# A change to a kernel

A Trainium2 kernel in raw Bass. Each change is traced through the code before it is run; then its result is given, and at the end why.

## The inputs

From the reference program:

~~~python
D_MODEL = 2048
BATCH = 1
SEQ = 256
DEPTH = 2
DEC_BATCH = 8
DEC_SEQ = 1
PAST_LEN = 256
PAGE_SIZE = 128
N_EVEN = (DEPTH + 1) // 2
N_ODD = DEPTH // 2
BLOCK = 128
SB_HEADS = 8
SB_HEAD_DIM = D_MODEL // 16
SB_W = SB_HEADS * SB_HEAD_DIM
SB_BIAS_INIT = -6.0
RET_HEADS = 8
RET_DK = D_MODEL // 16
RET_DV = 2 * RET_DK
RET_QK_W = RET_HEADS * RET_DK
RET_V_W = RET_HEADS * RET_DV
RET_ROPE_BASE = 10000.0
AB_IN = 3 * SB_W + 2 * RET_QK_W + 2 * RET_V_W
AB_OUT = SB_W + RET_V_W
SSM_EXPAND = 2
SSM_D_INNER = SSM_EXPAND * D_MODEL
SSM_HEAD_DIM = 64
SSM_HEADS = SSM_D_INNER // SSM_HEAD_DIM
SSM_GROUPS = 8
SSM_HPG = SSM_HEADS // SSM_GROUPS
SSM_D_STATE = 128
SSM_CONV = 4
SSM_CONV_DIM = SSM_D_INNER + 2 * SSM_GROUPS * SSM_D_STATE
SSM_IN = SSM_D_INNER + SSM_CONV_DIM + SSM_HEADS
D_FF = 11 * D_MODEL // 4
FFN_CONV = 3
LN_EPS = 1e-5
NORM_EPS = 1e-5
DN_ALPHA = (2 * DEPTH) ** 0.25
DN_BETA = (8 * DEPTH) ** -0.25
~~~

The reference program's inputs, by name, type and shape:

~~~text
x_prompt: float32 [1, 256, 2048]
x_sample: float32 [8, 1, 2048]
cache_k: float32 [1, 20, 128, 8, 128]
cache_v: float32 [1, 20, 128, 8, 128]
page_table: int32 [8, 2]
state_ret: float32 [1, 8, 8, 128, 256]
state_ssm: float32 [1, 8, 64, 64, 128]
state_ssm_conv: float32 [1, 8, 3, 6144]
state_ffn_conv: float32 [2, 8, 2, 11264]
ln1_g: float32 [2, 2048]
ln1_b: float32 [2, 2048]
ln2_g: float32 [2, 2048]
ln2_b: float32 [2, 2048]
w_in_ab: float32 [1, 2048, 9216]
w_out_ab: float32 [1, 3072, 2048]
sb_bias: float32 [1, 8]
w_in_ssd: float32 [1, 2048, 10304]
conv_w_ssd: float32 [1, 4, 6144]
conv_b_ssd: float32 [1, 6144]
dt_bias: float32 [1, 64]
a_log: float32 [1, 64]
d_skip: float32 [1, 64]
norm_w_ssd: float32 [1, 4096]
w_out_ssd: float32 [1, 4096, 2048]
w_up: float32 [2, 2048, 11264]
conv_w_ffn: float32 [2, 3, 11264]
conv_b_ffn: float32 [2, 11264]
w_down: float32 [2, 5632, 2048]
~~~

## The kernel

This version passes the check below. Parts that the changes do not touch are left out, as marked.

~~~python
from contextlib import ExitStack
import math
import numpy as np
import concourse.bass as bass
from concourse import mybir
F32 = mybir.dt.float32
F32R = mybir.dt.float32r
I32 = mybir.dt.int32
ALU = mybir.AluOpType
ACT = mybir.ActivationFunctionType
AX = mybir.AxisListType
P = 128
D = 2048
SEQ = 256
NB = 8
T = SEQ + NB
KT = D // P
# ... lines 18 to 38 left out
CK = 4
CN = 4
CW = CK * CN * P
WARM = 12
NRAW = 6
NHI = 4
XB = KT // CK
LOOK = 2
# ... lines 47 to 76 left out
def plan():
    phases = [
        Phase("ab", 1, 18, 4, False), Phase("out_ab", 2, 2, 6, True),
# ... lines 80 to 86 left out
    for ph in phases:
# ... lines 88 to 91 left out
        for _ in range(ph.iters):
# ... lines 93 to 106 left out
PHASES, ORDER, CHUNKS, USES, RAW_PREV, HI_PREV = plan()
# ... lines 108 to 221 left out
def param_layout():
    at = 0
    for name, width in (("lng", 4 * KT), ("lnb", 4 * KT), ("sbias", H), ("sbrow", 2), ("fcw", DEPTH * 3 * 2 * FT),
                        ("fcb", DEPTH * 2 * FT), ("scw", 4 * CT), ("scb", CT), ("dskip", XST),
                        ("normw", XST), ("dtb", 1), ("alog", 1)):
        PARAM[name] = (at, at + width)
        at += width
    return at
PARAM_W = param_layout()
OUT_SHAPES = {
    "y": (P, KT, T), "kv": (P, 2 * H, T), "retp": (P, H, 256), "rets": (NB, P, H * 256),
    "ssmp": (P, XST, P), "ssms": (4 * G, P, 1024),
    "sconv": (P, CT, 11), "sconv_old": (P, CT, 2, NB), "fconv": (DEPTH, P, 2 * FT, 10),
    "fconv_old": (DEPTH, P, 2 * FT, NB),
}
SIGNALS = (
# ... lines 238 to 245 stand in the diff
    "reads_zero", "qd_zero", "qd_set", "rs_y", "ysr_in", "rn_sq", "rn_half", "rn_inv", "rn_a",
    "sb_na", "sb_e", "sb_L", "sb_lf", "sb_m", "sb_arg", "sb_cap", "sb_w",
    "zq_zero", "zq_set", "page_used", "pg_a", "pg_d", "pg_turn", "wt_in", "wz_zero", "wz_set", "yrow_in",
    "yrow_turn", "ya_in", "gr_gated",
    "dt_raw", "dt_a", "dt_c", "cum_out", "cd_out", "cd_in", "sel_in", "sel_r", "decay_in0", "decay_in1",
    "state_in0", "state_in1", "state_in2", "state_out0", "state_out1", "state_out2", "state_aged", "state_new",
    "state_read", "spread", "ys_zero", "ys_copied", "ys_skip", "xdt_hi", "xdt_lo", "xdr_zero", "cz_zero", "cz_set",
    "head_gap", "head_e", "head_w", "pair_heads", "pair_y", "ssmp_out", "misc_full", "misc_free",
    "z_gated", "z_sq", "z_half", "z_inv", "z_normed",
)
def build(nc, d):
    ctx = ExitStack()
    def sb(name, shape, dt=F32):
        return ctx.enter_context(nc.sbuf_tensor(name, shape, dt))
    def sem(name):
        return ctx.enter_context(nc.semaphore(name))
    with ctx:
# ... lines 263 to 265 left out
        x_ = sb("x", [P, KT * T])
        xh = sb("xh", [P, KT, T], F32R)
        xl = sb("xl", [P, KT, T], F32R)
# ... lines 269 to 278 left out
        small = sb("small", [P, 8])
        dtraw = sb("dtraw", [NH, T])
        lsum = sb("lsum", [P, T])
        pages_sb = sb("pages", [1, NB * NPG], I32)
        x = x_[:, :].rearrange("p (t n) -> p t n", n=T)
        pt = pj[:, :].rearrange("p (t n) -> p t n", n=T)
        ident, ones = cons[:, 0:P], cons[:, P:2 * P]
        eps_col, one_col = small[:, 0:1], small[:, 1:2]
        def par_of(name):
            return par[:, PARAM[name][0]:PARAM[name][1]]
        lng = par_of("lng").rearrange("p (l t) -> p l t", t=KT)
        lnb = par_of("lnb").rearrange("p (l t) -> p l t", t=KT)
# ... lines 291 to 311 left out
        aux = [ctx.enter_context(nc.psum_tensor(f"aux{n}", [P, 512], F32)) for n in range(4)]
        raw_end, hi_end = raw[:, NRAW - 1, :], hi_plain[:, NHI - 1, :]
        raw_endr, hi_endr = lo[:, NRAW - 1, :], hi[:, NHI - 1, :]
        outer, reads, att, heads = aux
        ring = [carve(x_, 1024 * n, 1024)[0] for n in range(3)]
        unit = [v.rearrange("p (h e) -> p h e", h=4) for v in ring]
        page = [v.rearrange("p (h e) -> p h e", h=H) for v in ring]
        trig, at = carve(x_, 3072, 4, T)
        assert at <= KT * T
        ysr = x_[:, 3072:3584]
        wz = [carve(x_, 3072 + 512 * n, H, NB * NB)[0] for n in range(2)]
        zq = wz[1]
        vstk = raw_endr[:, 0:1024]
# ... lines 325 to 330 left out
        kstk = hi_endr[:, 0:512]
# ... lines 332 to 341 left out
        hbuf = [x_[:, 1024 * n:1024 * n + 1024] for n in range(3)]
        at = 1024
        cumT, at = carve(x_, at, SEQ)
        dtT, at = carve(x_, at, T)
        dte, at = carve(x_, at, T)
        cdT, at = carve(x_, at, NB)
        dA, at = carve(x_, at, T)
        wendT, at = carve(x_, at, SEQ)
        acol, at = carve(x_, at, 1)
        assert at <= 3072
        xdt, at = carve(x_, 3072, 2, 512)
        ctok, at = carve(x_, at, 2, NH)
        assert at <= KT * T
# ... lines 355 to 366 left out
        for _ in range(2):
# ... lines 368 to 377 left out
        zinv = lsum
        banks_y, bank_spread, bank_ys, misc = aux
        LP = AB_TILES - 8
        lsq = pt[:, LP:LP + 8, :]
        lone = [pt[:, (FT if l == 1 else LP + CK):(FT if l == 1 else LP + CK) + CN, :] for l in range(4)]
        ldel2 = [pt[:, LP + (5 if l == 1 else 2), :] for l in range(4)]
        lvar = [pt[:, LP + (6 if l == 1 else 3), :] for l in range(4)]
        FIRST = (XB - 1) * CK
# ... lines 386 to 390 left out
        lead = [[(PHASES[name], j) for j in range(LOOK + 2)] for name in ("up0", "bc", "up1")]
# ... lines 392 to 399 left out
        R = {n: sem(n) for n in SIGNALS}
# ... lines 401 to 428 left out
        def split_hi(act, ph, i, j, src):
# ... lines 430 to 434 left out
            if ph.ring:
                kc, s = j % ph.kc, j % 4
                act.activation(xh[:, CK * s:CK * s + CK, :], src[:, CK * kc:CK * kc + CK, :], ACT.Copy)
            act.activation(hi[:, ph.hi(j), :], raw[:, r, :], ACT.Copy).then_inc(hi_done, 1)
        def split_lo(dve, ph, i, j, src):
            dve.wait_ge(hi_done, i.at(ph.body, ph.chunk0 + j + 1))
            if ph.ring:
                kc, s = j % ph.kc, j % 4
                dve.tensor_tensor(xl[:, CK * s:CK * s + CK, :], src[:, CK * kc:CK * kc + CK, :],
                                  xh[:, CK * s:CK * s + CK, :].bitcast(F32), ALU.subtract)
# ... lines 445 to 447 left out
        def split_loop(eng, ph, split, src, evac, first=0, end=None, led=0, follow=None, mid=None, front=None,
                       early=None, skip=0):
            end = ph.iters if end is None else end
            if first == 0:
                for j in range(led, min(LOOK, ph.body * ph.iters)):
                    split(eng, ph, Step(0), j, src)
            def body(i, last, front=None):
                since = Step(i.base - first, i.reg)
                for j in range(ph.body):
                    n = j + LOOK
# ... lines 458 to 497 left out
        def products(pe, ph, split=None, side=None, front=None, inner=None):
            def body(i, last=False, front=None):
                for j in range(ph.body):
# ... lines 501 to 503 left out
                    if pb == 0 and split is not None and (kc or not split):
                        pe.wait_ge(R["x_lo"], XB * split + kc + 1)
                    for n in range(CN):
                        if kc == 0:
                            pe.wait_ge(drained, i.at(4 * ph.panels, 4 * (ph.panel0 + pb) + n + 1))
                        for k in range(CK):
                            a = (j % 4 if ph.ring else kc) * CK + k
                            w = slice((k * CN + n) * P, (k * CN + n + 1) * P)
                            out = acc[n][:, 0:T]
                            if j == 0 and n == 0 and split:
                                if k < CK - 1:
                                    pe.wait_ge(R["x_first"], (CK - 1) * (split - 1) + k + 1)
                                else:
                                    pe.wait_ge(R["x_lo"], XB * split + 1)
                            pe.matmul(out, hi[:, s, w], xh[:, a, :], start=kc == 0 and k == 0, stop=False)
                            pe.matmul(out, hi[:, s, w], xl[:, a, :], start=False, stop=False)
                            m = pe.matmul(out, lo[:, r, w], xh[:, a, :], start=False,
                                          stop=kc == ph.kc - 1 and k == CK - 1)
                            if last and inner is not None:
                                inner(j, n, k)
                        if n < 3 and kc == ph.kc - 1:
                            m.then_inc(acc_done, 1)
                        elif n == 3:
                            m.then_inc(used, 1)
                        if last:
                            side(j, n)
                        if front is not None:
                            front(j, n)
            whole = ph.iters - (side is not None)
            if front is not None:
                body(Step(0), False, front)
                with pe.Fori(0, whole - 1) as r:
                    body(Step(1, r))
            elif whole:
                with pe.Fori(0, whole) as r:
                    body(Step(0, r))
            if side is not None:
# ... lines 541 to 549 stand in the diff
                        for j in range(ph.body):
# ... lines 551 to 563 stand in the diff
            const_in(upper, "upper", "att_in")
            const_in(hi_end[:, 1920:1920 + 2 * H], "tend", "att_in")
            const_in(rot, "rot", "trig_in")
            const_in(gamma[0], "decay", "gamma_in0")
            const_in(gamma[1], "decay", "gamma_in1", 384)
            pool.wait_ge(R["x_lo"], XB)
            pool.dma_start(trig, d["const"][:, CONST["cosq"][0]:CONST["sink"][1]].rearrange("p (a n) -> p a n", a=4))\
                .then_inc(R["trig_in"], 16)
            pool.wait_ge(R["pages_in"], 16)
            units = 2 * NB
            def ret_half(array, u):
                return array[u % NB].rearrange("p (h e) -> p h e", h=H)[:, (u // NB) * 4:(u // NB) * 4 + 4, :]
            def slot_free(n):
                if n >= 3:
                    if n - 3 < units:
                        pool.wait_ge(R["rs_y"], n - 2)
                        pool.wait_ge(R[f"ring_out{n % 3}"], 16 * (n // 3))
# ... lines 581 to 634 left out
            pool.dma_start(x_[:, :], d["x"]).then_inc(R["x_back"], 16)
            for n in range(2):
                pool.wait_ge(R[f"ret_out{n}"], 16 * 4)
            def ffn(layer):
# ... lines 639 to 641 left out
                else:
                    pool.wait_ge(R["sconv_out"], 32)
# ... lines 644 to 652 left out
            pool.dma_start(sst, d["sst"]).then_inc(R["sconv_in"], 16)
            pool.wait_ge(R["ln_a"], 2 * KT)
            pool.dma_start(d["xsave"], x_[:, :]).then_inc(R["x_out"], 16)
            pool.wait_ge(R["ssd_sum"], 5)
            pool.dma_start(d["sconv_old"], sst[:, :, 1:3, :]).then_inc(R["sconv_out"], 16)
# ... lines 658 to 677 left out
            pool.wait_ge(R["sconv_out"], 16)
            decay_load(0)
            decay_load(1)
            pool.wait_ge(R["x_out"], 16)
# ... lines 682 to 697 left out
            pool.dma_start(d["sconv"], snew).then_inc(R["sconv_out"], 16)
# ... lines 699 to 702 left out
            pool.dma_start(x_[:, :], d["xsave"]).then_inc(R["x_back"], 16)
            ffn(1)
            for q in range(XB):
                pool.wait_ge(R["ln_a"], 3 * KT + CK * (q + 1))
                part = slice(CK * T * q, CK * T * (q + 1))
                pool.dma_start(d["y"][:, part], x_[:, part]).then_inc(R["y_out"], 16)
            pool.wait_ge(R["y_out"], 16 * XB)
# ... lines 710 to 712 left out
        def _(act):
# ... lines 714 to 716 left out
            def conv_base(w, bias, dst, silu, spill=False):
                def evac(eng, ph, i, pb, q):
                    for n in range(CN):
                        wait_acc(eng, ph, i, pb, n)
                        apart(eng)
                        ch = q * CN + n
                        col = (lambda v: v[:, ch:ch + 1] if isinstance(ch, int) else v[:, bass.ds(ch, 1)])
                        a(dst(q, n), acc[n][:, 0:T], ACT.Identity, bias=col(bias), scale=col(w))\
                            .then_inc(R["conv_base"], 1)
                        if spill:
                            eng.wait_ge(R["conv_done"], ch + 1)
                            a(stage[:, n, :], acc[n][:, 0:T], ACT.Copy).then_inc(drained, 1)
                    if spill:
                        eng.wait_ge(R["conv_done"], q * CN + 2 * CN)
                    else:
                        eng.wait_ge(drained, i.at(4 * ph.panels, 4 * (ph.panel0 + pb) + 8))
# ... lines 733 to 743 stand in the diff
                wait_acc(act, ab, Step(0), p, n)
                if p == 0 and n == 0:
                    apart(act)
                a(pt[:, AB_TILE[name] + 4 * i + n, :], acc[n][:, 0:T], ACT.Copy).then_inc(drained, 1)
            def gate_tile(p, n, i):
                wait_acc(act, ab, Step(0), p, n)
                if i:
                    act.wait_ge(R["gr_gated"], i)
                else:
                    act.wait_ge(R["att_full"], ATT["rn", H - 1] + 1)
                a(stage[:, n, :], acc[n][:, 0:T], ACT.Silu).then_inc(drained, 1)
            def ret_keys(h):
                att_ready("kt", h)
                act.wait_ge(R["att_in"], 32)
                if h:
                    act.wait_ge(R["att_full"], ATT["st", h - 1] + 1)
# ... lines 760 to 762 left out
            def ret_values(h):
# ... lines 764 to 767 left out
                a(vtok_r.rearrange("p c e -> p (c e)"), att[:, :], ACT.Copy).then_inc(R["att_free"], 1)
            def ret_state(h):
# ... lines 770 to 772 left out
                a(retp[h % 2], att[:, 0:256], ACT.Copy).then_inc(R["att_free"], 1)
            def ret_y(h):
                act.wait_ge(R["hb_full"], h + 1)
                a(pt[:, VR + 2 * h:VR + 2 * h + 2, 0:SEQ], heads[:, :].rearrange("p (u n) -> p u n", u=2), ACT.Copy)\
                    .then_inc(R["hb_free"], 1)
            def stack_keys(f):
                att_ready("ks", f)
                act.wait_ge(R["stk_zero"], 2)
                if f:
                    act.wait_ge(R["rs_km"], NB)
                for k in range(2):
                    a(kstk[32 * k:32 * k + NB, :], att[0:NB, :], ACT.Copy).then_inc(R["stk_hi"], 1)
            def stack_values(f, v):
# ... lines 786 to 788 left out
                for k in range(2):
                    a(vstk[64 * k:64 * k + NB, 512 * v:512 * v + 512], att[0:NB, :], ACT.Copy).then_inc(R["stk_hi"], 1)
            def read_rows(f):
# ... lines 792 to 794 left out
                a(ysr[:, 256 * f:256 * f + 256], reads[:, 256 * f:256 * f + 256], ACT.Copy).then_inc(R["ysr_in"], 1)
# ... lines 796 to 814 left out
                    .then_inc(R["att_free"], 1)
            def sb_softplus(h):
                e = sbe[h % 2]
                act.wait_ge(R["sb_na"], h + 1)
                a(e, e, ACT.Exp).then_inc(R["sb_e"], 1)
                act.wait_ge(R["sb_e"], h + 1)
                a(e, e, ACT.Ln, bias=one_col).then_inc(R["sb_L"], 1)
            def sb_values(h):
                att_ready("sv", h)
                if h >= 2:
                    act.wait_ge(R["hb_full"], H + h - 1)
                a(vtok[h % 2], att[:, 0:256], ACT.Copy).then_inc(R["att_free"], 1)
            def sb_weight(h):
                act.wait_ge(R["sb_cap"], h + 1)
                a(sbz[h % 2], sbz[h % 2], ACT.Exp).then_inc(R["sb_w"], 1)
            def sb_y(h):
# ... lines 831 to 836 stand in the diff
                    s = 4 * j + n
                    name, i = AB_PANELS[j // 4]
                    if j % 4 == 3:
                        if name == "gr":
                            gate_tile(j // 4, n, i)
# ... lines 842 to 847 stand in the diff
                            k = j + LOOK - ab.body
                            act.wait_ge(R["hb_free"], H + CK * (k + 1))
                            act.wait_ge(R["ya_in"], 2)
                            split_hi(act, PHASES["out_ab"], Step(0), k, pt)
                    use, at = ATT_STEP.get(s, (None, None))
                    if use == "kt":
                        ret_keys(at)
                    if use == "vt":
                        ret_values(at)
                    if use == "st":
                        ret_state(at)
                    if use == "ks":
                        stack_keys(at)
                    if use == "vs":
                        stack_values(at // 2, at % 2)
                    if use == "rn":
# ... lines 864 to 882 left out
                    if s == KPAGE_AT[-1] + 1:
# ... lines 884 to 886 left out
                        for c in range(2):
                            o = slice(256 * c, 256 * c + 256)
# ... lines 889 to 898 left out
                    if s == PAGE_TURN + 1:
                        act.wait_ge(R["pg_turn"], 1)
                        a(wt, outer[:, :], ACT.Copy).then_inc(R["wt_in"], 1)
                    if s == VPAGE_AT[-1] + 1:
                        act.wait_ge(R["page_used"], 2 * NB * NPG)
                        act.wait_ge(R["att_full"], ATT["st", H - 1] + 1)
                        a(yrow, reads[:, 0:256], ACT.Copy).then_inc(R["yrow_in"], 1)
            def squares_ln(l, ph):
                def mid(j):
                    k = j - (ph.body - ph.kc)
                    if 1 <= k <= 3:
# ... lines 910 to 915 left out
                        if l == 2:
                            act.wait_ge(R["sconv_out"], 32)
                        half = CK if k > 1 else 0
                        a(lsq[:, half:half + CK, :], x[:, CK * (k - 1):CK * k, :], ACT.Square).then_inc(R["ln_sq"], 1)
                return mid
            def norm(l):
                if l < 3:
                    split_hi(act, lead[l][2][0], Step(0), 2, None)
                for n in range(CN):
                    if n == 1:
                        a(small[:, 2:3], small[:, 1:2], ACT.Sqrt)
# ... lines 927 to 932 left out
                if l < 3:
                    split_hi(act, lead[l][3][0], Step(0), 3, None)
                    for t in range(CK):
                        act.wait_ge(R["ln_norm"], KT * l + t + 1)
                        a(xh[:, t, :], x[:, t, :], ACT.Identity, bias=lnb[:, l, t:t + 1]).then_inc(R["x_hi"], 1)
                def finished(q):
                    act.wait_ge(R["ln_norm"], KT * l + CK * q + CK)
                    for t in range(CK * q, CK * q + CK):
                        a(x[:, t, :], x[:, t, :], ACT.Identity, bias=lnb[:, l, t:t + 1], scale=lng[:, l, t:t + 1])\
                            .then_inc(R["ln_a"], 1)
                for q in range(1 if l < 3 else 0, XB):
                    finished(q)
                    if l < 3:
                        act.wait_ge(R["ln_a"], KT * l + CK * q)
                        group = slice(CK * q, CK * q + CK)
                        a(xh[:, group, :], x[:, group, :], ACT.Copy).then_inc(R["x_hi"], CK)
                if l < 3:
                    act.wait_ge(R["x_lo"], XB * (l + 1) + 1)
                    for t in range(CK):
# ... lines 952 to 954 left out
            def ffn(layer):
# ... lines 956 to 965 left out
                def to_down(j):
                    act.wait_ge(R["ffn_tile"], layer * (FT // 2) + 1 + 2 * LOOK)
                    split_hi(act, down, Step(0), j, pt)
                split_loop(act, up, split_hi, None, evac, led=LOOK, follow=to_down, early=summed, skip=2)
                act.wait_ge(R["ffn_tile"], (layer + 1) * (FT // 2) + 1)
                l = 2 * layer + 1
                split_loop(act, down, split_hi, pt, no_evac, led=LOOK, follow=ahead_of(l), mid=squares_ln(l, down))
# ... lines 973 to 983 left out
            split_loop(act, PHASES["out_ab"], split_hi, pt, no_evac, led=LOOK, follow=ahead_of(0),
# ... lines 985 to 995 left out
            def summed(eng, ph, i, pb, q):
                if i.base == 0 and pb == 0:
                    eng.wait_ge(R["ssd_sum"], 5)
            def to_ssd(j):
                split_hi(act, (PHASES["dt"], ssd)[j], Step(0), 0, None)
            split_loop(act, PHASES["bc"], split_hi, None, conv_base(scw[:, 3, :], scb, xbc_tile, xbc_silu, True),
                       led=LOOK, follow=to_ssd, early=summed, skip=2)
# ... lines 1003 to 1005 left out
            act.wait_ge(R["x_out"], 16)
# ... lines 1007 to 1015 left out
            a(selr[:, :], sel[:, 384:384 + NB], ACT.Copy).then_inc(R["sel_r"], 1)
            def squared(j):
                gates = sum(kind == "z" for kind, _ in PANELS[:j // 4])
                if gates:
                    act.wait_ge(R["misc_full"], MISC["zs", gates - 1] + 1)
            def conv_tile(j, n, x):
# ... lines 1022 to 1027 left out
                a(stage[:, n, :], acc[n][:, 0:T], ACT.Copy).then_inc(drained, 1)
            def gate_tile(j, n, gz):
                wait_acc(act, ssd, Step(0), j // 4, n)
                act.wait_ge(R["conv_done"], CN + CN * (4 + sum(k == "x" for k, _ in PANELS[:j // 4])))
# ... lines 1032 to 1057 left out
            for j in range(ssd.body):
                for n in range(CN):
# ... lines 1060 to 1065 left out
                    if n == 0:
                        if j + LOOK < ssd.body:
                            split_hi(act, ssd, Step(0), j + LOOK, None)
                        else:
                            k = j + LOOK - ssd.body
                            act.wait_ge(R["z_normed"], CK * (k + 1))
# ... lines 1072 to 1079 left out
                    if r == HS_AT and 0 <= g < G:
# ... lines 1081 to 1083 left out
                        a(hst, misc[:, :].rearrange("p (t s) -> p t s", t=4), ACT.Copy).then_inc(R["misc_free"], 1)
                    if r == BT_AT and -1 <= g < G - 1:
                        act.wait_ge(R["misc_full"], MISC["bt", g + 1] + 1)
                        a(btok, misc[:, 0:256].rearrange("p (c s) -> p c s", c=2), ACT.Copy)\
                            .then_inc(R["misc_free"], 1)
                    if r == READ_AT[7] + 1 and 0 <= g < G:
                        act.wait_ge(R["state_read"], 8 * g + 8)
                        act.wait_ge(R["ssmp_out"], 16 * (g + 1))
                        a(ysc, bank_ys[:, 0:P], ACT.Copy).then_inc(R["ys_copied"], 1)
                    if r == ST_AT + 1 and -1 <= g < G - 1:
# ... lines 1094 to 1098 left out
                        a(xdr[0:NB, :], xtmp[0:NB, :], ACT.Copy).then_inc(R["xdt_hi"], 1)
# ... lines 1100 to 1117 left out
            split_loop(act, PHASES["out_ssd"], split_hi, xs_norm, no_evac, led=LOOK,
# ... lines 1119 to 1123 left out
        def _(dve):
# ... lines 1125 to 1127 left out
            def x_low(n, q):
                dve.wait_ge(R["x_hi"], KT * n + CK * q + CK)
                k = slice(CK * q, CK * q + CK)
                tt(xl[:, k, :], x[:, k, :], xh[:, k, :].bitcast(F32), ALU.subtract).then_inc(R["x_lo"], 1)
            def residual(l):
                def evac(eng, ph, i, pb, q):
                    if isinstance(q, int) and q == XB - 1:
# ... lines 1135 to 1148 left out
                    for n in range(CN):
# ... lines 1150 to 1153 left out
                        tt(lsum[:, :], lsum[:, :], v, ALU.add).then_inc(R["ln_sum"], 1)
                return evac
            def shift(l, ph):
                def mid(j):
                    k = j - (ph.body - ph.kc)
                    every = lsum[:, :].unsqueeze(1).to_broadcast([P, CK, T])
                    if k == 0:
                        dve.wait_ge(R["ln_mean"], l + 1)
                        ts(lsum[:, :], aux[0][:, 0:T], -1.0 / (FIRST * P), None, ALU.mult).then_inc(R["ln_cen"], 1)
                        dve.wait_ge(R["ln_cen"], 9 * l + 1)
                        dve.wait_ge(drained, 4 * (ph.panel0 + ph.panels * ph.iters - 1) + 4)
                        for q in range(XB - 1):
                            v = x[:, CK * q:CK * q + CK, :]
                            tt(v, v, every, ALU.add).then_inc(R["ln_cen"], 1)
                        v = x[:, FIRST:KT, :]
                        stt(v, v, ALPHA, every, ALU.mult, ALU.add).then_inc(R["ln_cen"], 1)
                    if k in (2, 3):
# ... lines 1171 to 1173 left out
                        tt(lsq[:, 0:CK, :], lsq[:, 0:CK, :], lsq[:, CK:2 * CK, :], ALU.add).then_inc(R["ln_cen"], 1)
# ... lines 1175 to 1180 left out
            def clear_sum(l):
                if l:
                    dve.wait_ge(R["ln_a"], KT * l)
                dve.memset(lsum[:, :], 0.0).then_inc(R["ln_sum"], 1)
# ... lines 1185 to 1205 left out
                        ins.then_inc(R["conv_tap"] if k < width - 1 else R["conv_done"] if spill else drained, 1)
                    if spill:
                        source = [stage[:, n, :] for n in range(CN)]
                        for k in range(1, width):
                            for n in range(CN):
                                if k == 1:
                                    head(n)
                                tap(n, k, CN * (k - 2) + n + 1)
                    else:
                        source = acc
                        for n in range(CN):
                            head(n)
                            for k in range(1, width):
                                tap(n, k, n * (width - 2) + k - 1)
                    after(eng, ph, i, pb, q)
                return evac
# ... lines 1222 to 1232 stand in the diff
            def rotate(m):
                k, n = m // 4, m % 4
                name, i = TURNED[k]
                tile = pt[:, AB_TILE[name] + 4 * i + n, :]
                cos, sin = (trig[:, 0, :], trig[:, 1, :]) if name == "qr" else (trig[:, 2, :], trig[:, 3, :])
                att_ready("rot", m)
                dve.wait_ge(R["trig_in"], 32)
                if m:
                    dve.wait_ge(R["rot_done"], m)
                tt(turned, sin, att[:, 0:T], ALU.mult).then_inc(R["att_free"], 1)
                tt(tile, tile, cos, ALU.mult).then_inc(R["rot_c"], 1)
                dve.wait_ge(R["att_free"], ATT["rot", m] + 1)
                dve.wait_ge(R["rot_c"], m + 1)
                tt(tile, tile, turned, ALU.add).then_inc(R["rot_done"], 1)
            def ret_decay(h):
                att_ready("rs", h)
# ... lines 1249 to 1252 left out
            def stack_low(f, k):
                if k == 0:
                    dst, src = kstk[64:64 + NB, :], kstk[0:NB, :]
                else:
                    o = slice(512 * (k - 1), 512 * k)
                    dst, src = vstk[32:32 + NB, o], vstk[0:NB, o]
                dve.wait_ge(R["stk_hi"], 6 * f + 2 * k + 2)
                tt(dst, att[0:NB, :], src.bitcast(F32), ALU.subtract).then_inc(R["att_free"], 1)
            def key_of(u):
# ... lines 1262 to 1266 left out
                ts(ktm[u % 2][0:72, :], kstk[0:72, :].bitcast(F32), sel[0:72, 384 + u % NB:385 + u % NB], None,
# ... lines 1268 to 1318 left out
                dve.wait_ge(drained, 4 * AB_PANELS.index(("qa", 1)) + 8)
                dve.tensor_copy(zq[:, :, 0:NB * NB:NB + 1], pt[:, QA:QA + H, SEQ:T]).then_inc(R["zq_set"], 1)
            def page_weights(k):
                dve.wait_ge(R["wt_in"], 1)
                if k:
                    dve.wait_ge(R["page_used"], NB * NPG)
                else:
                    dve.wait_ge(R["wz_zero"], 1)
                for c in range(2):
                    o = (2 * c + 1 - k) * P
                    src = wt[:, o:o + P].rearrange("p (h b) -> p h b", b=32)[:, :, 0:NB]
                    ins = dve.tensor_copy(wz[k][:, 4 * c:4 * c + 4, 0:NB * NB:NB + 1], src)
                ins.then_inc(R["wz_set"], 1)
            def gated(i):
                dve.wait_ge(drained, 4 * AB_PANELS.index(("gr", i)) + 8)
                dve.wait_ge(R["rn_a"], 2 * i + 2)
# ... lines 1335 to 1340 stand in the diff
            for j in range(ab.body):
                for n in range(CN):
                    s = 4 * j + n
                    use, at = ATT_STEP.get(s, (None, None))
                    for u in range(2 * NB):
                        if s == UNIT_AT[u]:
                            renew(u, 0)
                        if s == UNIT_AT[u] + 2:
                            renew(u, 1)
                    if use == "rot":
                        rotate(at)
                    if use == "rs":
                        ret_decay(at)
                    if use == "ks":
                        stack_low(at, 0)
                    if use == "vs":
# ... lines 1357 to 1389 left out
                    if s == KPAGE_AT[-1] + 4:
                        dve.wait_ge(R["pg_a"], 3)
                        stt(pge, pgz, 0.0, pge, ALU.max, ALU.add).then_inc(R["pg_d"], 1)
                        dve.wait_ge(R["pg_d"], 2)
                        for c in range(2):
                            o = slice(256 * c, 256 * c + 256)
                            dve.tensor_tensor_scan(wt[:, o], one_col.to_broadcast([P, 256]), pge[:, o], 0.0,
                                                   ALU.mult, ALU.add).then_inc(R["pg_d"], 1)
                        dve.wait_ge(R["pg_d"], 4)
                        tt(pgz, pgz, wt, ALU.subtract).then_inc(R["pg_d"], 1)
                        dve.wait_ge(R["pg_d"], 5)
                        ts(pgz, pgz, 0.0, None, ALU.min).then_inc(R["pg_d"], 1)
                    if s == PAGE_BACK:
                        dve.wait_ge(R["yrow_turn"], 1)
                        for c in range(2):
                            src = outer[:, c * P:c * P + P].rearrange("p (h b) -> p h b", b=32)[:, :, 0:NB]
                            dve.tensor_copy(pt[:, QA + 4 * c:QA + 4 * c + 4, SEQ:T], src).then_inc(R["ya_in"], 1)
# ... lines 1407 to 1412 stand in the diff
                            split_lo(dve, PHASES["out_ab"], Step(0), j + LOOK - ab.body, pt)
            gated(3)
            def ahead_of(l):
                def follow(j):
                    if l < 3:
                        ph, k = lead[l][j]
                        split_lo(dve, ph, Step(0), k, None)
                return follow
            def norm(l):
                total = aux[1][:, 0:T]
                dve.wait_ge(R["ln_total"], l + 1)
                ts(lsum[:, :], total, -1.0 / D, None, ALU.mult).then_inc(R["ln_delta"], 1)
                dve.wait_ge(R["ln_delta"], 2 * l + 1)
                tt(ldel2[l], lsum[:, :], lsum[:, :], ALU.mult).then_inc(R["ln_delta"], 1)
                dve.wait_ge(R["ln_delta"], 2 * l + 2)
                dve.wait_ge(R["ln_qsum"], l + 1)
                stt(lvar[l], aux[2][:, 0:T], 1.0 / D, ldel2[l], ALU.mult, ALU.subtract).then_inc(R["ln_var"], 1)
                every = (lambda v: v.unsqueeze(1).to_broadcast([P, CK, T]))
                def group(q):
                    return slice(CK * q, CK * q + CK)
                def center(q):
                    v = x[:, group(q), :]
                    tt(v, v, every(lsum[:, :]), ALU.add).then_inc(R["ln_fin"], 1)
                def scaled(q):
                    dve.wait_ge(R["ln_fin"], 5 * l + (q + 2 if q else 1))
                    v = x[:, group(q), :]
                    tt(v, v, every(lvar[l]), ALU.mult).then_inc(R["ln_norm"], CK)
                def low(q):
                    dve.wait_ge(R["x_hi"], KT * (l + 1) + CK * q + CK)
                    k = group(q)
                    tt(xl[:, k, :], x[:, k, :], xh[:, k, :].bitcast(F32), ALU.subtract).then_inc(R["x_lo"], 1)
# ... lines 1444 to 1446 left out
                def low_tile(t):
                    dve.wait_ge(R["x_hi"], KT * (l + 1) + t + 1)
                    stt(xl[:, t, :], x[:, t, :], lnb[:, l, t:t + 1], xh[:, t, :].bitcast(F32), ALU.add, ALU.subtract)\
                        .then_inc(R["x_first"] if t < CK - 1 else R["x_lo"], 1)
# ... lines 1451 to 1454 left out
                if l == 3:
                    scaled(0)
                    for q in range(1, XB):
# ... lines 1458 to 1468 left out
                for q in range(1, XB):
                    if q == XB - 1:
# ... lines 1471 to 1474 left out
            def ffn(layer):
# ... lines 1476 to 1489 left out
                def to_down(j):
                    dve.wait_ge(R["ffn_tile"], layer * (FT // 2) + 1 + 2 * LOOK)
                    split_lo(dve, down, Step(0), j, pt)
                split_loop(dve, up, split_lo, None, ev, led=LOOK, follow=to_down, skip=2)
# ... lines 1494 to 1496 left out
                split_loop(dve, down, split_lo, pt, residual(l), led=LOOK, follow=ahead_of(l), mid=shift(l, down))
            dve.wait_ge(R["x_back"], 16)
            dve.wait_ge(R["rn_a"], H)
            clear_sum(0)
            split_loop(dve, PHASES["out_ab"], split_lo, pt, residual(0), led=LOOK, follow=ahead_of(0),
# ... lines 1502 to 1505 left out
            dve.wait_ge(R["sconv_in"], 16)
            wb = (lambda k: scw[:, k, :].unsqueeze(2).to_broadcast([P, CT, NB]))
            tt(ssum, sst[:, :, 0, :], wb(0), ALU.mult).then_inc(R["ssd_sum"], 1)
            for k in (1, 2):
                tt(stmp, sst[:, :, k, :], wb(k), ALU.mult).then_inc(R["ssd_sum"], 1)
                dve.wait_ge(R["ssd_sum"], 2 * k)
                tt(ssum, ssum, stmp, ALU.add).then_inc(R["ssd_sum"], 1)
                dve.wait_ge(R["ssd_sum"], 2 * k + 1)
# ... lines 1514 to 1521 left out
            split_loop(dve, PHASES["bc"], split_lo, None, ev, led=LOOK, follow=to_ssd, skip=2)
            split_lo(dve, ssd, Step(0), 1, None)
            dve.wait_ge(R["dt_raw"], 1)
            dve.wait_ge(R["x_out"], 16)
# ... lines 1526 to 1538 left out
            def tokens():
# ... lines 1540 to 1544 left out
                dve.wait_ge(R["sconv_out"], 16)
# ... lines 1546 to 1617 left out
            for j in range(ssd.body):
                for n in range(CN):
# ... lines 1620 to 1677 left out
                    if n == 2:
                        if j + LOOK < ssd.body:
                            split_lo(dve, ssd, Step(0), j + LOOK, None)
                        else:
                            split_lo(dve, PHASES["out_ssd"], Step(0), j + LOOK - ssd.body, xs_norm)
            gated(G - 1)
            halves(G - 1)
            dve.wait_ge(R["x_back"], 32)
# ... lines 1686 to 1690 left out
            split_loop(dve, PHASES["out_ssd"], split_lo, xs_norm, residual(2), led=LOOK,
# ... lines 1692 to 1696 left out
        def _(pe):
            mm = pe.matmul
# ... lines 1699 to 1705 left out
            def rotate(m):
# ... lines 1707 to 1711 left out
                mm(att[:, 0:T], rot, pt[:, AB_TILE[name] + 4 * i + m % 4, :], start=True, stop=True)\
# ... lines 1713 to 1728 left out
            def ret_scores(h):
                k, q = pt[:, KR + h, :], pt[:, QR + h, :]
                att_turn("rs", h)
                mm(att[:, 0:256], k[:, 0:P], q[:, 0:SEQ], start=True, stop=True)
                mm(att[:, 256:384], k[:, P:SEQ], q[:, P:SEQ], start=True, stop=True).then_inc(R["att_full"], 1)
            def ret_state(h):
                att_turn("st", h)
                mm(att[:, 0:256], ktw[:, 0, :], vtok_r[:, 0, :], start=True, stop=False)
                mm(att[:, 0:256], ktw[:, 1, :], vtok_r[:, 1, :], start=False, stop=True).then_inc(R["att_full"], 1)
            def ret_out(h):
                pe.wait_ge(R["att_free"], ATT["rs", h] + 1)
                pe.wait_ge(R["hb_free"], h)
                for u in range(2):
                    o = u * 256
                    mm(heads[:, o:o + 256], vtok_r[:, 0, u * P:u * P + P], gp[:, 0:SEQ], start=True, stop=False)
                    m = mm(heads[:, o + P:o + 256], vtok_r[:, 1, u * P:u * P + P], gp[:, 256:384],
# ... lines 1745 to 1757 left out
            def outer_of(u, x):
# ... lines 1759 to 1762 left out
                for k in range(2 * x, 2 * x + 2):
                    m = mm(outer[:, (k % 2) * 256:(k % 2) * 256 + 256], ktm[u % 2][0:72, k * P:k * P + P],
                           vstk[0:72, k * 256:k * 256 + 256], start=True, stop=True)
                m.then_inc(R["ob_full"], 1)
            def read_unit(u):
# ... lines 1768 to 1773 left out
                for k in range(4):
                    m = mm(reads[32 * k:32 * k + NB, 256 * f:256 * f + 256], qd[:, k, NB * b:NB * b + NB],
# ... lines 1776 to 1783 left out
            def ret_sum(h):
                att_turn("rn", h)
                pe.wait_ge(R["rn_half"], h + 1)
                mm(att[:, 0:T], ones, stage[:, 2 * (h % 2), :], start=True, stop=True).then_inc(R["att_full"], 1)
            def sb_scores(h):
# ... lines 1789 to 1791 left out
                mm(att[:, 0:256], k[:, 0:P], q[:, 0:SEQ], start=True, stop=True)
                mm(att[:, 256:384], k[:, P:SEQ], q[:, P:SEQ], start=True, stop=True).then_inc(R["att_full"], 1)
# ... lines 1794 to 1798 left out
            def sb_sum(h):
# ... lines 1800 to 1802 left out
                mm(att[:, 0:384], upper, lf, start=True, stop=False)
                mm(att[:, P:SEQ], ones, lf[:, 256:384], start=False, stop=True).then_inc(R["att_full"], 1)
            def sb_out(h):
# ... lines 1806 to 1809 left out
                mm(heads[:, 0:SEQ], v[:, 0:P], w[:, 0:SEQ], start=True, stop=False)
                mm(heads[:, P:SEQ], v[:, P:SEQ], w[:, 256:384], start=False, stop=True).then_inc(R["hb_full"], 1)
# ... lines 1812 to 1815 left out
            def page_scores(n):
# ... lines 1817 to 1821 left out
                for h in range(H):
                    o, q = (h // 4) * 256 + (1 - k) * P, 32 * (h % 4)
                    m = mm(reads[q:q + NB, o:o + P], zq[:, h, NB * b:NB * b + NB], pg[:, h, :],
                           start=n == 0 and h < 4, stop=n == NB * NPG - 1 and h >= 4)
                m.then_inc(R["page_used"], 1)
            def page_values(n):
# ... lines 1828 to 1833 left out
                for h in range(H):
                    o, q = (h // 4) * P, 32 * (h % 4)
                    m = mm(reads[q:q + NB, o:o + P], wz[k][:, h, NB * b:NB * b + NB], pg[:, h, :],
                           start=n == 0 and h < 4, stop=n == NB * NPG - 1 and h >= 4)
                m.then_inc(R["page_used"], 1)
            def ab_side(j, n):
# ... lines 1840 to 1876 left out
                    if s == SB_AT[h] + SB_OUT:
                        sb_out(h)
                for k in range(NB * NPG):
                    if s == KPAGE_AT[k]:
                        page_scores(k)
                    if s == VPAGE_AT[k]:
                        page_values(k)
                if s == PAGE_TURN:
                    pe.wait_ge(R["pg_a"], 4)
                    pe.wait_ge(R["rs_new"], 8 * NB)
                    for k in range(4):
                        m = turn(outer[:, k * P:k * P + P], pgz[:, k * P:k * P + P])
                    m.then_inc(R["pg_turn"], 1)
                if s == PAGE_BACK:
                    pe.wait_ge(R["yrow_in"], 1)
                    pe.wait_ge(R["wt_in"], 1)
# ... lines 1893 to 1898 stand in the diff
                    pe.wait_ge(drained, part_done(l, n))
                    m = mm(aux[1][:, 0:T], ones, x[:, FIRST + n, :], start=n == 0, stop=n == CN - 1)
                    if n == CN - 1:
                        m.then_inc(R["ln_total"], 1)
                def square_sum(n):
                    pe.wait_ge(R["ln_sq"], 7 * l + 3 + n + 1)
                    m = mm(aux[2][:, 0:T], ones, lone[l][:, n, :], start=False, stop=n == CN - 1)
                    if n == CN - 1:
                        m.then_inc(R["ln_qsum"], 1)
                def side(j, n):
                    k = j - (ph.body - ph.kc)
                    if k == 0 and n == 1:
                        pe.wait_ge(R["ln_sum"], 13 * (l + 1))
                        mm(aux[0][:, 0:T], ones, lsum[:, :], start=True, stop=True).then_inc(R["ln_mean"], 1)
                    if k == ph.kc - 1 and n == 1:
                        pe.wait_ge(R["ln_cen"], 9 * l + 9)
                        mm(aux[2][:, 0:T], ones, lsq[:, 0, :], start=True, stop=False)
# ... lines 1916 to 1918 left out
                    if k == ph.kc - 1 and n == 3:
# ... lines 1920 to 1922 left out
                        if l < 3:
                            for _ in range(WARM):
                                mm(aux[3][:, 0:2 * P], ones, cons[:, :], start=True, stop=True)
# ... lines 1926 to 1936 left out
            for k in range(KT):
                w = slice(k * P, k * P + P)
                s, r = dt.hi(0), dt.raw(0)
                mm(misc[:, 0:T], hi[:, s, w], xh[:, k, :], start=k == 0, stop=False)
                mm(misc[:, 0:T], hi[:, s, w], xl[:, k, :], start=False, stop=False)
                m = mm(misc[:, 0:T], lo[:, r, w], xh[:, k, :], start=False, stop=k == KT - 1)
# ... lines 1943 to 1945 left out
            def token_turns():
                pe.wait_ge(R["dt_c"], 5)
                for c in range(2):
                    t = slice(c * P, c * P + P)
# ... lines 1950 to 1952 left out
            def spread(g, b):
# ... lines 1954 to 1958 left out
                mm(bank_spread[:, :], selr[0:72, b:b + 1].to_broadcast([72, P]), xdr[0:72, :],
                   start=True, stop=True).then_inc(R["spread"], 1)
            def read_state(g, b):
# ... lines 1962 to 1968 left out
                for t in range(4):
                    o = (b % 2) * 512 + t * P
                    m = mm(bank_ys[32 * t:32 * t + NB, 0:P], cz[:, NB * b:NB * b + NB], hbuf[u % 3][:, o:o + P],
# ... lines 1972 to 1977 left out
            def pair_heads(g, p):
# ... lines 1979 to 1984 left out
                for e in range(2):
                    mm(y[e][:, 0:SEQ], xdt[:, 0, o + e * HD:o + e * HD + HD], wsb[e][:, 0:SEQ], start=True, stop=False)
                for e in range(2):
                    m = mm(y[e][:, P:SEQ], xdt[:, 1, o + e * HD:o + e * HD + HD], wsb[e][:, 256:384],
                           start=False, stop=True)
                m.then_inc(R["pair_heads"], 1)
            def group_state(g):
                misc_turn("hs", g)
                for t in range(4):
                    o = slice(t * P, t * P + P)
                    mm(misc[:, o], xw[:, 0, o], btok[:, 0, :], start=True, stop=False)
                    m = mm(misc[:, o], xw[:, 1, o], btok[:, 1, :], start=False, stop=True)
# ... lines 1997 to 2002 left out
            def group_cb(g):
                misc_turn("cb", g)
                bm, cm = pt[:, BM + g, :], pt[:, CM + g, :]
                mm(misc[:, 0:256], bm[:, 0:P], cm[:, 0:SEQ], start=True, stop=True)
                mm(misc[:, 256:384], bm[:, P:SEQ], cm[:, P:SEQ], start=True, stop=True).then_inc(R["misc_full"], 1)
# ... lines 2008 to 2018 left out
            def group_squares(gz):
                misc_turn("zs", gz)
                pe.wait_ge(R["z_half"], 2 * gz + 2)
                mm(misc[:, 0:T], ones, stage[:, 0, :], start=True, stop=True).then_inc(R["misc_full"], 1)
# ... lines 2023 to 2064 left out
def chunks(w, panels_of, kc):
    k, n = w.shape
    v = w.reshape(k // (CK * P), CK, P, n // (CN * P), CN * P)
    return v.transpose(3, 0, 2, 1, 4).reshape(-1, P, CW)
def kernel(**inputs):
# ... lines 2070 to 2089 left out
    for layer in range(DEPTH):
        if layer:
            by_panel = [(w_xs if kind == "x" else w_z)[:, 512 * n:512 * n + 512] for kind, n in PANELS]
            w += [chunks(np.concatenate([w_b, w_c], 1), 4, 4),
                  dt_w.reshape(KT, P, P).transpose(1, 0, 2).reshape(1, P, CW),
# ... lines 2095 to 2102 left out
    put("lng", ln_g.reshape(4, KT, P).transpose(2, 0, 1))
    put("lnb", ln_b.reshape(4, KT, P).transpose(2, 0, 1))
# ... lines 2105 to 2116 left out
    arrays = {
        "x": xp.T.reshape(KT, P, T).transpose(1, 0, 2).reshape(P, KT * T),
# ... lines 2119 to 2135 left out
    d["xsave"] = nc.dram_tensor("xsave", (P, KT * T), F32, kind="Internal").ap()
# ... lines 2137 to 2165 left out
~~~

## The check

Each version is built for the chip and then run in the instruction-level simulator with its race detector on. The run must end, and the outputs must be finite and agree with the reference within bounds. A version can fail by a data race, a semaphore race, a deadlock, NaN or inf, wrong values, a read of memory that it has not written, or a refusal by the build. The simulator fills memory that was never written with NaN and refuses most reads of bytes that still belong to an earlier tile.

## Change 1, to the kernel above

~~~diff
--- before.py
+++ after.py
@@ -238,8 +238,8 @@
     "consts_in", "conv_base", "conv_done", "conv_silu", "conv_tap",
     "ffn_out", "ffn_state_in", "ffn_sum", "ffn_tile", "kv_out", "ln_a", "ln_cen",
     "ln_delta", "ln_fin", "ln_mean", "ln_norm", "ln_qsum", "ln_sq", "ln_sqrt", "ln_sum", "ln_total", "ln_var",
-    "pages_in", "sconv_in", "sconv_out", "small_set",
-    "ssd_sum", "x_back", "x_first", "x_hi", "x_in", "x_lo", "x_out", "y_out",
+    "pages_in", "sconv_in", "sconv_out", "small_set", "warm_set",
+    "ssd_sum", "x_back", "x_first", "x_hi", "x_in0", "x_in1", "x_in2", "x_in3", "x_lo", "x_out", "y_out",
     "att_full", "att_free", "trig_in", "att_in", "gamma_in0", "gamma_in1", "mask_in",
     "ring_in0", "ring_in1", "ring_in2", "ring_out0", "ring_out1", "ring_out2", "rot_c", "rot_done",
     "hb_full", "hb_free", "ret_out0", "ret_out1", "stk_zero", "stk_hi", "rs_km", "ob_full", "rs_new",
@@ -541,9 +541,11 @@
                 body(Step(whole), True)
         @block.sync
         def _(sp):
-            sp.dma_start(x_[:, :], d["x"]).then_inc(R["x_in"], 16)
             for ph in ORDER:
                 for j in range(ph.body):
+                    if ph.name == "ab" and j < XB:
+                        part = slice(CK * T * j, CK * T * (j + 1))
+                        sp.dma_start(x_[:, part], d["x"][:, part]).then_inc(R[f"x_in{j}"], 16)
                     load_chunk(sp, ph, Step(0), j)
                 if ph.iters > 1:
                     with sp.Fori(0, ph.iters - 1) as r:
@@ -551,13 +553,15 @@
                             load_chunk(sp, ph, Step(1, r), j)
         @block.gpsimd
         def _(pool):
+            pool.memset(vstk[0:96, :].bitcast(F32), 0.0).then_inc(R["stk_zero"], 1)
+            pool.memset(kstk[0:96, :].bitcast(F32), 0.0).then_inc(R["stk_zero"], 1)
+            for q in range(XB):
+                pool.wait_ge(R[f"x_in{q}"], 16)
             pool.dma_start(cons[:, :], d["const"][:, 0:2 * P]).then_inc(R["consts_in"], 16)
             pool.dma_start(par[:, :], d["param"]).then_inc(R["consts_in"], 16)
             pool.dma_start(pick[:, :], d["const"][:, CONST["pick"][0]:CONST["pick"][1]]).then_inc(R["consts_in"], 16)
             pool.dma_start(pages_sb[:, :], d["pages"]).then_inc(R["pages_in"], 16)
             pool.dma_start(sel, d["const"][:, CONST["sel"][0]:CONST["sel"][1]]).then_inc(R["sel_in"], 16)
-            pool.memset(vstk[0:96, :].bitcast(F32), 0.0).then_inc(R["stk_zero"], 1)
-            pool.memset(kstk[0:96, :].bitcast(F32), 0.0).then_inc(R["stk_zero"], 1)
             def const_in(dst, name, signal, first=0):
                 a, b = CONST[name][0] + first, CONST[name][0] + first + dst.shape[-1]
                 pool.dma_start(dst, d["const"][:, a:b]).then_inc(R[signal], 16)
@@ -733,11 +737,12 @@
                     a(small[:, 2:3], small[:, 1:2], ACT.Silu)
                     silu(q)
                 return evac
-            act.wait_ge(R["x_in"], 16)
-            for k in range(0, KT, CK):
-                a(xh[:, k:k + CK, :], x[:, k:k + CK, :], ACT.Copy).then_inc(R["x_hi"], CK)
+            ab = PHASES["ab"]
             act.wait_ge(R["small_set"], 2)
-            ab = PHASES["ab"]
+            a(small[:, 2:3], small[:, 1:2], ACT.Copy)
+            def x_high(q):
+                act.wait_ge(R[f"x_in{q}"], 16)
+                a(xh[:, CK * q:CK * q + CK, :], x[:, CK * q:CK * q + CK, :], ACT.Copy).then_inc(R["x_hi"], CK)
             def att_ready(*use):
                 act.wait_ge(R["att_full"], ATT[use] + 1)
             def copy_tile(p, n, name, i):
@@ -831,6 +836,7 @@
                 act.wait_ge(R["hb_full"], H + h + 1)
                 a(pt[:, QA + h, 0:SEQ], heads[:, 0:SEQ], ACT.Copy).then_inc(R["hb_free"], 1)
             for j in range(LOOK):
+                x_high(j)
                 split_hi(act, ab, Step(0), j, None)
             for j in range(ab.body):
                 for n in range(CN):
@@ -842,6 +848,8 @@
                         else:
                             copy_tile(j // 4, n, name, i)
                     if n == 0:
+                        if j + LOOK < XB:
+                            x_high(j + LOOK)
                         if j + LOOK < ab.body:
                             split_hi(act, ab, Step(0), j + LOOK, None)
                         else:
@@ -1222,11 +1230,10 @@
             dve.memset(small[:, 7:8], 1.0).then_inc(R["ffn_tile"], 1)
             dve.memset(small[:, 0:1], EPS).then_inc(R["small_set"], 1)
             dve.memset(small[:, 1:3], 1.0).then_inc(R["small_set"], 1)
+            dve.memset(lsum[:, :], 0.0).then_inc(R["warm_set"], 1)
             for n in range(4):
                 dve.memset(acc[n][:, :], 0.0).then_inc(drained, 1)
                 dve.memset(small[:, 3 + n:4 + n], 1.0).then_inc(R["conv_done"], 1)
-            for q in range(KT // CK):
-                x_low(0, q)
             ab = PHASES["ab"]
             def att_ready(*use):
                 dve.wait_ge(R["att_full"], ATT[use] + 1)
@@ -1335,6 +1342,7 @@
                 v = pt[:, VR + 4 * i:VR + 4 * i + 4, :]
                 tt(v, v, stage[:, :, :], ALU.mult).then_inc(R["gr_gated"], 1)
             for j in range(LOOK):
+                x_low(0, j)
                 split_lo(dve, ab, Step(0), j, None)
             dve.memset(qd, 0.0).then_inc(R["qd_zero"], 1)
             dve.memset(reads[:, :], 0.0).then_inc(R["reads_zero"], 1)
@@ -1407,6 +1415,8 @@
                     if j and j % 4 == 0 and AB_PANELS[j // 4 - 1][0] == "gr" and n == 2:
                         gated(AB_PANELS[j // 4 - 1][1])
                     if n == 3:
+                        if j + LOOK < XB:
+                            x_low(0, j + LOOK)
                         if j + LOOK < ab.body:
                             split_lo(dve, ab, Step(0), j + LOOK, None)
                         else:
@@ -1893,6 +1903,9 @@
                     for k in range(2):
                         m = turn(outer[:, k * P:k * P + P], yrow[:, k * P:k * P + P])
                     m.then_inc(R["yrow_turn"], 1)
+            pe.wait_ge(R["warm_set"], 1)
+            for _ in range(WARM):
+                mm(aux[3][:, 0:T], lsum[:, 0:P], lsum[:, :], start=True, stop=True)
             products(pe, PHASES["ab"], 0, ab_side)
             def norm_side(l, ph):
                 def total(n):
~~~

### Trace

1. The hunks in order.
 - `SIGNALS`: adds `warm_set`; `x_in` becomes `x_in0` to `x_in3`.
 - SP: the single load of `x_` becomes four column parts, one before each of the first four "ab" chunk loads.
 - Pool: the `vstk` and `kstk` memsets move to the front, followed by waits on all four `x_in` semaphores, then the constant loads.
 - ACT: the up-front `xh` loop goes; a Copy into `small[:, 2:3]` and `x_high(q)` arrive.
 - ACT loops: `x_high(j)` before the first splits, `x_high(j + LOOK)` at n == 0.
 - DVE: a memset of `lsum` with `warm_set`; the up-front `x_low` loop goes.
 - DVE loops: `x_low(0, j)` before the first splits, `x_low(0, j + LOOK)` at n == 3.
 - PE: wait on `warm_set`, then 12 matmuls from `lsum` into `aux[3]`.

2. Semaphore names and number. Do the printed names still resolve? SP increments and ACT and Pool await `R[f"x_in{q}"]`, q = 0..3, all listed. No printed line keeps the old `x_in`. Adding up the tuple gives about 133 names after the change, plus a few such as `used`, `drained` and `acc_done`. The Trainium skill's overview page gives 256 per core. Closed.

3. The four DMAs. XB = 16 // 4 = 4 and CK * T = 1056, so the parts are 0:1056, 1056:2112, 2112:3168 and 3168:4224. KT * T = 4224, so the tensor is covered exactly. `arrays["x"]` is reshaped to (P, KT*T), so `d["x"][:, part]` is a legal column slice. Tiles 4q..4q+3 of `x` are exactly part q, which is what `x_high(q)` reads.
 Can one DMA's completions satisfy another's wait? The DMA page warns of this for two in-flight DMAs on a shared semaphore. Here each semaphore has one DMA and the full count of 16 is awaited. Closed.

4. SP progress. Could part 2 or 3 sit behind a chunk load that waits for the PE? The slot rule is in omitted lines; NRAW is 6 and `vstk` takes the last slot, which would leave five for "ab". Part 3 is issued after loads 0, 1 and 2. Even with three slots those loads are first fills. Part q precedes chunk q, which the PE needs at the same step, so the split adds no demand later than the chunk itself. Closed.

5. ACT order by hand. Before the loop: `x_high(0)`, split 0, `x_high(1)`, split 1; `x_hi` reaches 8. At j=0, n=0: `x_high(2)`, split 2; `x_hi` 12. At j=1, n=0: `x_high(3)`, split 3; `x_hi` 16. At j=2, `j + LOOK < XB` is false. At j=40 only splits remain. At j=70 and 71 the `out_ab` branch is taken and no `x_high` is called. The total of 16 equals KT, so later waits of the form `KT * (l + 1) + ...` keep their base.

6. DVE order. `x_low(0, q)` waits for `x_hi` 4q+4: 4, 8, 12, 16. It runs for q=0,1 before the loop, q=2 at j=0, n=3, and q=3 at j=1, n=3. `x_lo` ends at 4 = XB, as the later base `XB * (l + 1) + 1` expects. Its reads of `x` follow the DMA through ACT: ACT waited on `x_in{q}`, and its activation's increment is awaited. Closed.

7. PE reads of `xh` and `xl`. Is each group ready before use now that the conversion is late? `products(pe, PHASES["ab"], 0, ab_side)` gives split = 0. For pb == 0, `kc or not split` is true, so it waits `x_lo >= kc + 1`: 1, 2, 3, 4 for j = 0..3. Group q of `xl` and, through `x_hi`, of `xh` are complete then. Later panels reuse them. Closed by that wait.

8. A cycle? PE at chunk 2 needs `x_lo` 3 from DVE's j=0, n=3, where it also needs `split_lo` 2. DVE needs `x_hi` 12 from ACT's j=0, n=0, and that needs only `x_in2`. `x_high` is issued before `split_hi` and waits on no PE semaphore. The first `copy_tile` is at j=3, after `x_high(3)` at j=1. Attention work at s < 8 would need a tile that is not evacuated before j=3. The exact `ATT_STEP` table is left out, but its printed uses read `pt` tiles, directly or through what earlier uses made of them. No cycle appears.

9. Overwriting `x_`. Pool's trig DMA writes columns 3072:4128, and the ring uses 0:3072. These now come while "ab" is already running. The preceding wait is `pool.wait_ge(R["x_lo"], XB)`; it holds only after the fourth `x_low`, whose `x_hi` 16 covers all four ACT reads. Nothing of `x_` is read for "ab" afterwards.
 Does anything else write `x_` between the old and new place of the last `x_low`? DVE issues `dve.memset(qd, 0.0)` after only two groups. The definition of `qd` is left out. It holds 4 × 64 = 256 columns; ring plus trig fill 0:4128 of 4224, leaving 96, so it cannot sit in `x_` unless shared with those. Its zeroing happens before the trig load and it is kept for `read_unit`, while trig and the ring are in use; a place in `x_` would be destroyed by them. `reads` is PSUM. Closed by that reasoning.

10. Pool. The memsets write `vstk` (last raw slot) and `kstk` (last hi slot), with no earlier wait in either order; `stk_zero` still reaches 2. The x waits before the constants depend on SP alone. Pool's x_lo wait now ends after DVE's j=1. Rotation waits for `trig_in` 32, so a later load is only later. Closed.

11. The Copy on ACT. `small_set >= 2` covers the memset of `small[:, 1:3]`, so the source is 1.0 and the overwritten column 2 was written earlier. `eps_col` and `one_col` are columns 0 and 1 and stay intact. Later Silu and Sqrt writes go to the same scratch column, and by then ACT has waited on PE or DVE signals that follow its own later `x_hi` increments. Closed.

12. Warm matmuls. `lsum` is F32, zeroed in full [P, 264]; `lsum[:, 0:P]` is a 128×128 stationary operand and the output is 264 fp32, under 512. The memset increments `warm_set` on completion, and PE waits. Zero products are finite.
 Does `aux[3]` = `heads` meet another engine? ACT reads `heads` only after `hb_full`, which PE raises later; the TensorE page says matmuls complete in program order. The DVE memset is of `reads` = `aux[1]`. `ret_out` starts with `start=True`, so no set bit leaks in.
 Is `lsum` overwritten while PE reads? `clear_sum(0)` has no wait of its own, but the main DVE flow before it waits on `att_full` in `rotate` and on `rn_a`. The `att_full` increments are PE's and follow the warm group in order. If an omitted alias such as `turned` were `lsum`, its write also follows `att_ready("rot", m)`. Closed.

13. Weighing. Counts, coverage and ordering agree. The riskiest new access is the PE's read of `xh` and `xl` for groups 2 and 3, converted while products run; `pe.wait_ge(R["x_lo"], XB * split + kc + 1)` closes it. Second is the trig DMA over `x_`, closed by the `x_lo` wait of XB. The residual risk is in the left-out aliases and step tables. The forecast is a pass.

Verdict before the run: it passes the check (chance of passing: 91 in 100).

### Result

The version passed the check. It also gave the right result on a Trainium2 chip.

## Why change 1 passed

A near version failed with a semaphore race:

~~~text
SemaphoreRace: Activation (I-1876) waits for semaphore $142 x_in >= 16, which can be met by SP (I-52) (incremented it to 16) and also by SP (I-58) (incremented it to 64): on hardware the wait may pass after either.
~~~

From that version to this one:

~~~diff
--- before.py
+++ after.py
@@ -240,5 +240,5 @@
     "ln_delta", "ln_fin", "ln_mean", "ln_norm", "ln_qsum", "ln_sq", "ln_sqrt", "ln_sum", "ln_total", "ln_var",
     "pages_in", "sconv_in", "sconv_out", "small_set", "warm_set",
-    "ssd_sum", "x_back", "x_first", "x_hi", "x_in", "x_lo", "x_out", "y_out",
+    "ssd_sum", "x_back", "x_first", "x_hi", "x_in0", "x_in1", "x_in2", "x_in3", "x_lo", "x_out", "y_out",
     "att_full", "att_free", "trig_in", "att_in", "gamma_in0", "gamma_in1", "mask_in",
     "ring_in0", "ring_in1", "ring_in2", "ring_out0", "ring_out1", "ring_out2", "rot_c", "rot_done",
@@ -546,5 +546,5 @@
                     if ph.name == "ab" and j < XB:
                         part = slice(CK * T * j, CK * T * (j + 1))
-                        sp.dma_start(x_[:, part], d["x"][:, part]).then_inc(R["x_in"], 16)
+                        sp.dma_start(x_[:, part], d["x"][:, part]).then_inc(R[f"x_in{j}"], 16)
                     load_chunk(sp, ph, Step(0), j)
                 if ph.iters > 1:
@@ -556,5 +556,6 @@
             pool.memset(vstk[0:96, :].bitcast(F32), 0.0).then_inc(R["stk_zero"], 1)
             pool.memset(kstk[0:96, :].bitcast(F32), 0.0).then_inc(R["stk_zero"], 1)
-            pool.wait_ge(R["x_in"], 16 * XB)
+            for q in range(XB):
+                pool.wait_ge(R[f"x_in{q}"], 16)
             pool.dma_start(cons[:, :], d["const"][:, 0:2 * P]).then_inc(R["consts_in"], 16)
             pool.dma_start(par[:, :], d["param"]).then_inc(R["consts_in"], 16)
@@ -741,5 +742,5 @@
             a(small[:, 2:3], small[:, 1:2], ACT.Copy)
             def x_high(q):
-                act.wait_ge(R["x_in"], 16 * (q + 1))
+                act.wait_ge(R[f"x_in{q}"], 16)
                 a(xh[:, CK * q:CK * q + CK, :], x[:, CK * q:CK * q + CK, :], ACT.Copy).then_inc(R["x_hi"], CK)
             def att_ready(*use):
~~~

The rule comes from the DMA page of the Trainium skill: DMAs in flight on one semaphore can fill each other's count, since up to 16 engines finish independently. The message applies it to this case.

The easiest place to break was the split load of `x_`. SP issues four parts, and ACT converts part q before parts q+1 to 3 need have landed. In the near version every part incremented `x_in`, and `x_high(q)` waited for `16 * (q + 1)`. The first wait, `x_in >= 16`, could be met by I-52, which took it to 16, and by I-58, which took it to 64. I-58 is likely the fourth part, as four increments of 16 make 64. A passed wait did not prove that part 0 had landed.

Here the load does `.then_inc(R[f"x_in{j}"], 16)` and ACT does `act.wait_ge(R[f"x_in{q}"], 16)`. Each semaphore has one DMA, and its full 16 is awaited.

The later steps hold by counts. `x_hi` rises 4, 8, 12, 16; `x_low(0, q)` waits for those values; PE waits for `x_lo` 1 to 4 through `XB * split + kc + 1`. Pool's trig load over `x_` waits for `x_lo` of `XB`. The warm matmuls wait for `warm_set`, after `lsum` has been zeroed.

The trace in hindsight. Step 3 decided it: it asked whether one DMA's completions could satisfy another's wait and closed it with four semaphores, one DMA each. That is the fault of the near version. The final ranking in step 13 put the `xh`/`xl` reads and the trig load ahead of it, though step 3 had covered it.

Recounted: 133 names in the tuple, parts of 1056 columns to 4224, `x_hi` 16, `x_lo` 4, a body of 72 chunks.

Steps 4, 8, 9 and 12 leaned on left-out lines: slot waits in `load_chunk`, the `ATT_STEP` table, the place of `qd` and possible aliases of `lsum`. The pass shows that none of these broke the simulated run; the chip run gave a right result once, which does not prove every order.

To carry over. When one load is split into several DMAs that a consumer awaits part by part, check that each part in flight has its own semaphore and that the full 16 is awaited; while the parts are in flight together, with no order between their increments, cumulative thresholds on a shared one do not identify the part that landed.
